# A change to a kernel

A Trainium2 kernel in Tile. Each change is traced through the code before it is run; then its result is given, and at the end why.

## The inputs

From the reference program:

~~~python
D_MODEL = 1024
BATCH = 1
SEQ = 1024
DEPTH = 1
HG_HEADS = 4
HG_DK = 128
HG_DV = 128
HG_CHUNK = 64
HG_QK_WIDTH = HG_HEADS * HG_DK
HG_V_WIDTH = HG_HEADS * HG_DV
ATT_Q_HEADS = 8
ATT_KV_HEADS = 2
ATT_GROUP = ATT_Q_HEADS // ATT_KV_HEADS
ATT_HEAD_DIM = 64
ATT_Q_WIDTH = ATT_Q_HEADS * ATT_HEAD_DIM
ATT_KV_WIDTH = ATT_KV_HEADS * ATT_HEAD_DIM
WINDOW = 128
ATT_BLOCK = 128
PROJ_SIZES = (HG_QK_WIDTH, HG_QK_WIDTH, HG_V_WIDTH, HG_V_WIDTH,
              ATT_Q_WIDTH, ATT_KV_WIDTH, ATT_KV_WIDTH, D_MODEL, D_MODEL)
PROJ_WIDTH = sum(PROJ_SIZES)
N_GROUPS = 4
EXPERTS_PER_GROUP = 8
N_EXPERTS = N_GROUPS * EXPERTS_PER_GROUP
TOP_K_IN_GROUP = 2
D_EXPERT = 512
MOE_BLOCK = 256
DN_ALPHA = (2.0 * DEPTH) ** 0.25
DN_BETA = (8.0 * DEPTH) ** -0.25
LN_EPS = 1e-5
RMS_EPS = 1e-6
NEG_INF = -1e30
kernel_name = "hybrid_hgrn2_swa_hiermoe_deepnorm"
_drawn_inputs = setup_inputs
def setup_inputs(seed: int = 0) -> dict:
    key = jax.random.key(seed)
    ks = jax.random.split(key, 20)
    n = jax.random.normal
    f32 = jnp.float32
    L = DEPTH
    return {
        "x": n(ks[0], (BATCH, SEQ, D_MODEL), f32),
        "lb_logits": 0.1 * n(ks[1], (DEPTH + 1, HG_QK_WIDTH), f32),
        "w_in": n(ks[2], (L, D_MODEL, PROJ_WIDTH), f32) * D_MODEL ** -0.5,
        "hg_norm_w": 1.0 + 0.02 * n(ks[3], (L, HG_DV), f32),
        "sinks": 0.5 * n(ks[4], (L, ATT_Q_HEADS), f32),
        "w_branch_a": n(ks[5], (L, HG_V_WIDTH, D_MODEL), f32) * HG_V_WIDTH ** -0.5,
        "w_branch_b": n(ks[6], (L, ATT_Q_WIDTH, D_MODEL), f32) * ATT_Q_WIDTH ** -0.5,
        "w_out": n(ks[7], (L, D_MODEL, D_MODEL), f32) * (D_MODEL ** -0.5 * DN_BETA),
        "ln1_g": 1.0 + 0.02 * n(ks[8], (L, D_MODEL), f32),
        "ln1_b": 0.02 * n(ks[9], (L, D_MODEL), f32),
        "router_group_w": n(ks[10], (L, D_MODEL, N_GROUPS), f32) * D_MODEL ** -0.5,
        "router_group_b": 0.01 * n(ks[11], (L, N_GROUPS), f32),
        "router_expert_w": n(ks[12], (L, D_MODEL, N_EXPERTS), f32) * D_MODEL ** -0.5,
        "router_expert_b": 0.01 * n(ks[13], (L, N_EXPERTS), f32),
        "w_exp_gate": n(ks[14], (L, N_EXPERTS, D_MODEL, D_EXPERT), f32) * D_MODEL ** -0.5,
        "w_exp_up": n(ks[15], (L, N_EXPERTS, D_MODEL, D_EXPERT), f32) * D_MODEL ** -0.5,
        "w_exp_down": n(ks[16], (L, N_EXPERTS, D_EXPERT, D_MODEL), f32) * (D_EXPERT ** -0.5 * DN_BETA),
        "ln2_g": 1.0 + 0.02 * n(ks[17], (L, D_MODEL), f32),
        "ln2_b": 0.02 * n(ks[18], (L, D_MODEL), f32),
    }
def setup_inputs(seed=0):
    import zlib
    import numpy as np
    out = dict(_drawn_inputs(seed))
    spreads = {}
    factors = {'lb_logits': 7.395,
     'hg_norm_w': 22.478,
     'sinks': 19.7,
     'router_group_b': 25.445,
     'router_expert_b': 5.706,
     'ln2_g': 8.265,
     'ln2_b': 8.349}
    for name, (base, spread) in spreads.items():
        noise = np.random.default_rng([zlib.crc32(name.encode()), seed]).standard_normal(out[name].shape)
        drawn = base * np.exp(spread * noise) if base else spread * noise
        out[name] = __import__('jax').numpy.asarray(drawn.astype(out[name].dtype))
    for name, factor in factors.items():
        out[name] = (out[name] * factor).astype(out[name].dtype)
    return out
~~~

## The kernel

This version passes the check below. Parts that the changes do not touch are left out, as marked.

~~~python
import numpy as np
import concourse.bass as bass
import concourse.tile as tile
from concourse import mybir
F32 = mybir.dt.float32
F32R = mybir.dt.float32r
I32 = mybir.dt.int32
AF = mybir.ActivationFunctionType
ALU = mybir.AluOpType
AX = mybir.AxisListType
PSUM = bass.MemoryType.PSUM
DRAM = bass.MemoryType.DRAM
T = 1024
D = 1024
NE = 32
# ... lines 16 to 20 left out
LAST = (7, 15, 23, 31)
ORDER = tuple(e for e in range(NE) if e not in LAST) + LAST
RUNS = [slice(b, b + 32) for b in range(0, 128, 32)]
LEVELS = (64, 32, 16, 8, 4, 2, 1)
def constants():
# ... lines 26 to 33 left out
    parts["slot"] = np.tile(np.arange(128)[None, :], (128, 1))
# ... lines 35 to 42 left out
    where, at, arrays = {}, 0, []
    for k, a in parts.items():
# ... lines 45 to 47 left out
        arrays.append(a)
# ... lines 49 to 51 left out
class Builder:
    S2 = {"ob", "as", "aph", "apl", "ach", "acl", "oT", "hq", "hk", "hl", "hv", "hg", "hkd", "hkT", "hqb", "hst", "hE", "hS", "hsq", "ho",
          "rxT", "rlT", "hh", "hth", "htl"}
    NQ = 18
    NX = 9
    NRAW = 14
    LA = 3
# ... lines 59 to 61 left out
    def tile(self, shape, dt, tag, bufs, name=None):
# ... lines 63 to 69 left out
    def q8(self, shape, dt=F32, name="q8"):
        return self.tile(shape, dt, "q8", self.NQ, name)
    def q4(self, shape, pair, dt=F32):
        if pair in self.pairs:
            t = self.pairs.pop(pair)[:, 1024:2048]
# ... lines 75 to 119 left out
    def setup(self):
        nc, a = self.nc, self.a
        nc.scalar.preload_act_table_set("natural_log_exp_and_others")
        self.const = self.tile([128, NCORE], F32, "base", 1, "const")
        self.mhalf = self.tile([128, 8], F32, "base", 1, "mhalf")
# ... lines 125 to 127 left out
        self.zd = dr.tile([T, D], F32, name="zd")
# ... lines 129 to 151 left out
    def split_x(self, half, raws):
        self.xh.append([])
        self.xl.append([])
        for raw in raws:
            h, l = self.halved(raw)
            self.xh[half].append(h)
            self.xl[half].append(l)
# ... lines 159 to 198 left out
    def weave(main, filler, total, start=0.0):
        fed, t = 0.0, 0.0
        for i, fn in enumerate(main):
# ... lines 202 to 204 left out
            fn()
        while t is not None:
            t = next(filler, None)
    def att_proj(self):
# ... lines 209 to 212 left out
        x0.append(self.load_x(0, 1))
        raw.append(self.wload_half(2048, 1))
# ... lines 215 to 226 left out
        def first():
            w, xs = [], self.split_x(0, x0)
            gens = [self.proj_T(w, ct, 0) for ct in range(2)]
            for j in range(4):
                next(xs)
                if j % 2 == 0:
                    w.append(self.wsplit_half(raw[j // 2]))
# ... lines 234 to 239 left out
        w = first()
# ... lines 241 to 252 left out
        for half in range(2):
# ... lines 254 to 259 left out
            vts.append(vt)
# ... lines 261 to 266 left out
    def attention(self):
        nc = self.nc
        lo, hi = slice(0, 64), slice(64, 128)
        V = {}
# ... lines 271 to 321 left out
        def turn(n, g):
            s = V.pop(("s", n, g))
# ... lines 324 to 336 left out
        def values(n, g):
            o_ps = self.bank("pa", (128, 4, 128))
            todo = [(b, p) for b, parts in V.pop(("p", n, g)) for p in parts]
            for j in range(2):
                for k, (b, p) in enumerate(todo):
                    nc.tensor.matmul(o_ps[:, 2 * j:2 * j + 2], self.av[:, b, j], p[:, 2 * j:2 * j + 2],
                                     start=k == 0, stop=k == len(todo) - 1)
# ... lines 344 to 349 left out
            if g:
                self.store_T(V.pop(("o", n)), self.obd, n)
# ... lines 352 to 358 left out
        return [fn for _, fn in sorted(groups, key=lambda t: t[0])]
# ... lines 360 to 383 left out
        self.nw = self.tile([128, 128], F32, "base", 1, "nw")
        nc.sync.dma_start(self.nw, a["norm_w"].partition_broadcast(128))
    def stream(self):
# ... lines 387 to 389 left out
        raws = [self.wload(cols.pop(0)), self.wload(cols.pop(0))]
        w = self.wsplit(raws.pop(0))
        for p in plan:
# ... lines 393 to 397 left out
            w = self.wsplit(raws.pop(0)) if raws else None
            if cols:
                raws.append(self.wload(cols.pop(0)))
# ... lines 401 to 455 left out
    def hgrn(self):
        nc = self.nc
        mm = nc.tensor.matmul
        V = {}
# ... lines 460 to 469 left out
        def load(n):
            t0 = slice(n * 128, n * 128 + 128)
            for nm, src in (("hl", self.hl[:, :, t0]), ("hk", self.hk[:, :, t0]), ("hq", self.hq[:, :, t0]),
                            ("hv", self.hv[t0].rearrange("p (h k) -> p h k", h=4)),
                            ("hg", self.hg[t0].rearrange("p (h k) -> p h k", h=4))):
                V[nm, n] = self.tile([128, 4, 128], F32, nm, 2)
                nc.sync.dma_start(V[nm, n], src)
# ... lines 477 to 503 left out
        def level(n, h, pp, shift):
            e, st = V.pop(("e", n, h)), V["st", n]
# ... lines 506 to 513 left out
            def post():
# ... lines 515 to 521 left out
            return post
# ... lines 523 to 527 left out
        def levels(n, hs):
# ... lines 529 to 531 left out
            for post in posts:
                post()
# ... lines 534 to 553 left out
        def state(n):
            kd, v, ebl = V.pop(("kd", n)), V["hv", n], V["d", n][2]
# ... lines 556 to 566 left out
        def output(n):
            st, v, qb, gt = V.pop(("st", n)), V["hv", n], V["d", n][1], V["hg", n]
# ... lines 569 to 582 left out
        def out(n):
            self.out_T(V.pop(("o", n)).rearrange("p h d -> p (h d)"), self.oad, n, "pb")
        none = lambda: None
        groups = []
        for n in range(8):
            at = 4 * n
            groups += [(at, lambda n=n: (prep_diag(n), prep_levels(n, (1, 2))), lambda n=n: levels(n, (1, 2))),
                       (at + 1, lambda n=n: prep_levels(n, (4, 8)), lambda n=n: levels(n, (4, 8))),
                       (at + 2, lambda n=n: (n < 7 and load(n + 1), prep_levels(n, (16, 32))), lambda n=n: levels(n, (16, 32))),
# ... lines 592 to 595 left out
        load(0)
# ... lines 597 to 608 left out
    def mixing_loads(self):
# ... lines 610 to 623 left out
        def load_gates(half, jt):
            self.gates[jt] = []
            for b in range(2):
                g = self.st2()
                nc.sync.dma_start(g, self.gated[8 * b + jt, :, half * 512:half * 512 + 512])
                self.gates[jt].append(g)
        return load_wab, load_o, load_gates
    def at(self, b, fn, first=False):
        d = self.stages.setdefault(b, [])
        d.insert(0 if first else len(d), fn)
    def halves(self, dst, key, raw, eng=None):
        dst[key] = self.halved(raw, eng)
    def mixing_start(self):
        load_wab, load_o, load_gates = self.loads = self.mixing_loads()
        def first():
            for j in range(4):
                load_o(-2, 0, "ba"[j // 2], j % 2)
        def second():
            for fn in self.stages.pop(-2):
                fn()
# ... lines 644 to 646 left out
        def third():
            for fn in self.stages.pop(-2):
                fn()
            load_wab(2, 1)
        return first, second, third
    def mixing(self):
# ... lines 653 to 668 left out
        wo, xr, mg, u, before = {}, {}, {}, {}, {}
        wab, ot, gates, stages, halves = self.wab, self.ot, self.gates, self.stages, self.halves
        load_wab, load_o, load_gates = self.loads
        def at(d, b, fn):
            d.setdefault(b, []).append(fn)
# ... lines 674 to 681 left out
        def branch(half, jt):
            pss = []
            h, l = wab.pop(jt)
            for b, nm in enumerate("ab"):
# ... lines 686 to 689 left out
                pss.append(ps)
# ... lines 691 to 694 left out
            def post():
                ga, gb = gates.pop(jt)
# ... lines 697 to 701 left out
            return post
        def project(b, i, c):
# ... lines 704 to 713 left out
            def post():
# ... lines 715 to 721 left out
            return post
        def norm(b, i, t, mv):
            for c in range(2):
                self.scale(t, mv, g1, b1, c)
            self.at(b + 2 * (i < 7), lambda: store(i, t))
# ... lines 727 to 729 left out
            for n, d in enumerate(batch[1]):
                fn = self.batch[n]
                if n < 2:
                    self.at(b + d, lambda fn=fn: fn(i, t))
                elif i == batch[0][-1]:
                    self.late_stages.setdefault(b + d, []).append(fn)
        def store(i, t):
            for d in (self.x1d, self.zd):
                nc.sync.dma_start(d[i * 128:i * 128 + 128, :], t)
        main = []
        for half in range(2):
            b0 = 16 * half
            for jt in range(8):
                main.append(lambda b, half=half, jt=jt: branch(half, jt))
# ... lines 744 to 747 left out
            for i in range(4 * half, 4 * half + 4):
                bi = b0 + 8 + 2 * (i % 4)
                for c in range(2):
                    main.append(lambda b, i=i, c=c: project(b, i, c))
# ... lines 752 to 757 left out
        for b in range(24, 31):
            if b != 27:
                at(before, b, lambda b: self.fetch())
        at(before, 6, lambda b: constants())
        tick, gen = 0, None
        while tick < 2 * len(main) or stages or self.late_stages:
            post = None
            if tick < 2 * len(main):
                if tick % 2 == 0:
                    for fn in before.pop(tick // 2, []):
                        fn(tick // 2)
                    gen = main[tick // 2](tick // 2)
                    next(gen)
                else:
                    post = self.run(gen)
            due = stages.get(tick, [])
            while due:
                due.pop(0)()
            stages.pop(tick, None)
            if post:
                post()
            for fn in self.late_stages.pop(tick, []):
                fn()
            self.warm(self.WARM.get(tick, 0))
            tick += 1
            if tick >= 2 * len(main) - 1:
                for _ in range(2 if tick < 2 * len(main) + 1 else 1):
                    self.fetch(True)
# ... lines 786 to 799 left out
    def small(self, n, nm, bufs=1):
        return self.tile([128] + (list(n) if isinstance(n, tuple) else [n]), F32, "r" + nm, bufs)
    BATCHES = ((0, 1), (4, 5, 6, 10, 14)), ((2, 3), (4, 5, 6, 10, 14)), ((4, 5), (2, 3, 4, 6, 7)), ((6, 7), (1, 2, 2, 3, 4))
    def router(self, batch):
        nc, vec, t = self.nc, self.nc.vector, self.small
        V = {}
# ... lines 806 to 808 left out
        def turn(i, x1):
            V["xT", i] = []
            for j in range(2):
# ... lines 812 to 816 left out
                V["xT", i].append(xT)
        def logits(i, _):
            lg = self.pa[0:36, 0:128]
            for j, xT in enumerate(V.pop(("xT", i))):
# ... lines 821 to 831 left out
        def choose():
# ... lines 833 to 847 left out
            for j in range(2):
                ms.append(first_max(em, 32, "ab"[j], eid[:, :, j:j + 1]))
# ... lines 850 to 857 left out
            sums = [self.asum]
            for k in range(n):
                new = t(32, "sum", 6)
                if sums[-1] is None:
                    vec.tensor_copy(new, asg[:, k])
                else:
                    vec.tensor_add(new, sums[-1], asg[:, k])
                sums.append(new)
            self.asum = sums[-1]
            vec.tensor_reduce(gs, ge, axis=AX.X, op=ALU.add)
            V["r"] = asg, oh, sums, gs, d
        def place():
            asg, oh, sums, gs, d = V["r"]
            b0 = batch[0]
            rk = self.pa[:, 288:288 + 32 * n].rearrange("p (n c) -> p n c", n=n)
            for k in range(n):
                nc.tensor.matmul(rk[:, k], self.c("lt"), asg[:, k], start=True, stop=sums[k] is None)
                if sums[k] is not None:
                    nc.tensor.matmul(rk[:, k], self.c("ones"), sums[k], start=False, stop=True)
            wt = self.wt[:, b0:b0 + n]
            pay = self.x4([128, n, 2, 2, 32], F32, "rpay")
            for k in range(n):
                vec.tensor_scalar(pay[:, k, :, 0], oh[:, k], self.c("tok")[:, b0 + k:b0 + k + 1], None, op0=ALU.mult)
            den = t((n, 1), "den")
            vec.tensor_scalar(den, d, ALPHA, ALPHA, op0=ALU.mult, op1=ALU.add)
            vec.tensor_mul(den, den, gs)
            vec.reciprocal(wt[:, :, 0:1], den)
            vec.tensor_mul(wt[:, :, 1:2], wt[:, :, 0:1], d)
            rr = t((n, 2, 32), "rr", 1)
            for j in range(2):
                vec.tensor_mul(rr[:, :, j], oh[:, :, j], rk)
            vec.tensor_reduce(self.rank[:, b0:b0 + n], rr, axis=AX.X, op=ALU.add)
            at = self.x4([128, n, 2, 128], F32, "rat")
            for k in range(n):
                for j in range(2):
                    vec.tensor_scalar(pay[:, k, j, 1], oh[:, k, j], wt[:, k, j:j + 1], None, op0=ALU.mult)
            for k in range(n):
                for j in range(2):
                    vec.tensor_scalar(at[:, k, j], self.c("slot"), self.rank[:, b0 + k, j:j + 1], None, op0=ALU.is_equal)
            V["t"] = at, pay
        def enter():
            at, pay = V["t"]
            for k in range(n):
                for j in range(2):
                    nc.tensor.matmul(self.table, at[:, k, j], pay[:, k, j].rearrange("p c e -> p (c e)"),
                                     start=batch[k] + j == 0, stop=batch[k] == 7 and j == 1)
        return turn, logits, choose, place, enter
    def slots(self):
        nc = self.nc
        self.xg = [self.x4(name=f"xg{i}") for i in range(2)]
        for t in self.xg:
            nc.gpsimd.memset(t, 0.0)
        self.gi = self.tile([128, 32], I32, "base", 1, "gi")
        self.tw = self.tile([128, 32], F32, "base", 1, "tw")
        nc.vector.tensor_scalar(self.gi, self.table[:, 0:32], FAR, None, op0=ALU.add)
        nc.vector.tensor_copy(self.tw, self.table[:, 32:64])
        for e in range(2):
            self.gather(e)
        self.V = {}
        for i in range(self.LA):
            self.halve(i)
        cn = self.pa[:, 416:448]
        nc.tensor.matmul(cn, self.c("ones"), self.asum, start=True, stop=True)
        mx = self.tile([128, 1], F32, "cmx", 1)
        nc.vector.tensor_reduce(mx, cn, axis=AX.X, op=ALU.max)
        self.most = self.tile([128, 1], I32, "base", 1, "cmi")
        nc.vector.tensor_copy(self.most, mx)
        self.warm(20)
    def column(self, t, e):
        x = ORDER[e]
        return t[:, x:x + 1]
    def gather(self, e):
        if e < NE:
            self.gather_rows(self.xg[e % 2], self.x1d, e)
    def gather_rows(self, to, rows, e):
        self.nc.gpsimd.indirect_dma_start(to, None, rows, bass.IndirectOffsetOnAxis(ap=self.column(self.gi, e), axis=0),
                                          bounds_check=T - 1, oob_is_err=False)
    def accumulate(self, idx, y):
        self.nc.gpsimd.indirect_dma_start(self.zd, bass.IndirectOffsetOnAxis(ap=idx, axis=0), y, None,
                                          bounds_check=T - 1, oob_is_err=False, compute_op=ALU.add)
    def first_pieces(self):
        self.pieces = []
        def gu(e):
            self.pieces.extend((e, m, kp) for m in ("w_g", "w_u") for kp in range(4))
        def d(e):
            self.pieces.extend((e, "w_d", k) for k in range(4))
        gu(0)
        for e in range(NE - 1):
            gu(e + 1)
            d(e)
# ... lines 948 to 954 stand in the diff
            return
        e, m, k = self.pieces[2 * n]
        r = self.q8([128, 2, D] if m == "w_d" else [128, 4, 512], name="er")
        ins = self.nc.sync.dma_start(r, self.a[m][ORDER[e], k // 2])
        if n >= self.DEEP:
            self.after(ins, self.fetched[n - self.DEEP])
        self.fetched.append(ins)
        self.raws[n] = r
    DEEP = 4
    def after(self, ins, other, why="order"):
        D_ = mybir.DependencyInfo(mybir.DependencyClass.Sync, mybir.DependencyReason.DATA)
        self.tc.add_manual_dep(getattr(ins, "ins", ins), getattr(other, "ins", other).name, D_, reason=why)
    def turn_x(self, e):
        nc = self.nc
        if e >= NE:
            return
        x = self.xg[e % 2]
        pss = []
        for j in range(2):
            ps = self.bank("pb", (128, 4, 128))
            for k in range(4):
                nc.tensor.transpose(ps[:, k], x[:, (4 * j + k) * 128:(4 * j + k + 1) * 128], self.c("ident"))
            pss.append(ps)
        def post():
            whole = self.whole(e, "w_g")
            xh = self.x4([128, 8, 128], F32 if whole else F32R, "xh")
            xl = None if whole else self.x4([128, 8, 128], F32R, "xl")
            for j, ps in enumerate(pss):
                if whole:
                    nc.scalar.copy(xh[:, 4 * j:4 * j + 4], ps)
                else:
                    self.split(xh[:, 4 * j:4 * j + 4], xl[:, 4 * j:4 * j + 4], ps)
            self.V["x", e] = xh, xl
            self.gather(e + 2)
        return post
    def turn_h(self, e):
        nc = self.nc
        hh = self.V.pop(("h", e))
        ps = self.bank("pb", (128, 4, 128))
        for k in range(4):
            nc.tensor.transpose(ps[:, k], hh[:, k * 128:k * 128 + 128], self.c("ident"))
        def post():
            if self.whole(e, "w_d"):
                th, tl = self.tile([128, 4, 128], F32, "hth", 2), None
                nc.scalar.copy(th, ps)
            else:
                th = self.tile([128, 4, 128], F32R, "hth", 2)
                tl = self.tile([128, 4, 128], F32R, "htl", 2)
                self.split(th, tl, ps)
            self.V["hT", e] = th, tl
        return post
    def product(self, out, xh, xl, h, l, start, stop):
        if l is None:
            self.nc.tensor.matmul(out, xh, h, start=start, stop=stop)
        else:
            self.mm3(out, xh, xl, h, l, start, stop)
    def piece(self, e, m, k):
        nc = self.nc
        part = lambda t, *i: None if t is None else t[(slice(None),) + i]
        if m == "w_d":
            th, tl = self.V["hT", e]
            if k == 0:
                self.V["d", e] = self.bank("mm"), self.bank("mm")
            if e == NE - 1:
                if k < 3:
                    return None
                todo = [(c, j) for c in range(2) for j in range(4)]
            else:
                todo = [(c, k) for c in range(2)]
            for c, j in todo:
                h, l = self.V["w", e, m, j]
                cs = slice(512 * c, 512 * c + 512)
                self.product(self.V["d", e][c], th[:, j], part(tl, j), h[:, 0, cs], part(l, 0, cs), j == 0, j == 3)
            return (lambda: self.result(e)) if k == 3 else None
        h, l = self.V.pop(("w", e, m, k))
        if k == 0:
            self.V[m, e] = self.bank("mm")
        ps = self.V[m, e]
        xh, xl = self.V["x", e]
        for i in range(2):
            self.product(ps, xh[:, 2 * k + i], part(xl, 2 * k + i), h[:, i], part(l, i), k + i == 0, k == 3 and i == 1)
        if k < 3:
            return None
        def post():
            if m == "w_g":
                hh = self.tile([128, 512], F32, "hh", 2)
                nc.scalar.activation(hh, ps, AF.Silu)
                self.V["h", e] = hh
            else:
                hh = self.V["h", e]
                nc.vector.tensor_mul(hh, hh, ps)
        return post
    def result(self, e):
        nc = self.nc
        pss = self.V.pop(("d", e))
        tw = self.column(self.tw, e)
        if e >= NE - len(LAST):
            self.finish(e, pss, tw)
            return
        y = self.x4(name="y")
        for j, ps in enumerate(pss):
            nc.scalar.activation(y[:, j * 512:j * 512 + 512], ps, AF.Copy, scale=tw)
        self.accumulate(self.column(self.gi, e), y)
    def halve(self, i):
        if i >= len(self.pieces):
            return
        raw = self.raws[i // 2]
# ... lines 1062 to 1069 stand in the diff
        self.warm(6)
        post()
        self.steps = {}
        def turn(i, fn):
            post = fn()
            self.step(i + 1, post)
        at = {p: i for i, p in enumerate(self.pieces)}
        turns = {3: [lambda: self.turn_x(1)]}
        for e in range(NE):
            g = at[e, "w_u", 3] + 4
            turns.setdefault(g, []).append(lambda e=e: self.turn_h(e))
            if e + 2 < NE:
                turns.setdefault(at[e, "w_d", 1], []).append(lambda e=e: self.turn_x(e + 2))
# ... lines 1083 to 1097 stand in the diff
        while self.steps:
            self.now = min(self.steps)
            for fn in self.steps.pop(self.now):
                fn()
    def final(self, first):
        nc = self.nc
        self.zs, self.zf, self.stores = [], {}, []
        def constants():
            self.g2 = self.bcast("ln2_g", "x4")
# ... lines 1107 to 1113 stand in the diff
            self.gather_rows(self.zf[e], self.zd, e)
        def sums(i):
            s = self.tile([128, 1], F32, "fs", 3)
            nc.scalar.activation(self.x4(name="w"), self.zs[i], AF.Copy, accum_out=s)
            return s
        def store(i):
# ... lines 1120 to 1130 stand in the diff
        if s.shape[1] == 2:
            vec.tensor_scalar(m, s[:, 0:1], s[:, 1:2], -1.0 / D, op0=ALU.add, op1=ALU.mult)
        else:
            vec.tensor_scalar(m, s, -1.0 / D, None, op0=ALU.mult)
        def square():
            nc.scalar.activation(self.x4(name="w"), z, AF.Square, bias=m, accum_out=v)
        def gain():
            self.rsqrt(v, 1.0 / D, LN_EPS / ALPHA ** 2)
            vec.scalar_tensor_tensor(z, z, m, self.g2, op0=ALU.add, op1=ALU.mult)
        def shift():
            vec.scalar_tensor_tensor(z, z, v, self.b2, op0=ALU.mult, op1=ALU.add)
            then()
        for n, fn in ((1, square), (2, gain), (4, shift)):
            self.step(self.now + n, fn)
    def finish(self, e, pss, tw):
        nc = self.nc
        z, s = self.zf[e], self.tile([128, 2], F32, "fs2", 3)
        for j, ps in enumerate(pss):
            c = slice(j * 512, j * 512 + 512)
            nc.vector.scalar_tensor_tensor(z[:, c], ps, tw, z[:, c], op0=ALU.mult, op1=ALU.add, accum_out=s[:, j:j + 1])
        def write():
            ins = nc.gpsimd.indirect_dma_start(self.a["out"], bass.IndirectOffsetOnAxis(ap=self.column(self.gi, e), axis=0), z, None,
                                               bounds_check=T - 1, oob_is_err=False)
            for other in self.stores:
                self.after(ins, other)
        self.norm2(z, s, lambda: self.step(max(self.stored, self.now), write) if self.now < self.stored else write())
    def overflow(self):
        tc, nc = self.tc, self.nc
        rv = nc.values_load(self.most[0:1, 0:1], min_val=0, max_val=T, skip_runtime_bounds_check_because="counts of T tokens")
        with tc.If(rv > 128):
            with tc.For_i(128, rv, 128):
                self.next_places()
                with tc.For_i(0, NE, 1) as e:
                    self.more(e)
    def next_places(self):
        nc, vec = self.nc, self.nc.vector
        vec.tensor_scalar(self.rank, self.rank, -128.0, None, op0=ALU.add)
        tab = self.bank("tb", (128, 64))
        for i in range(8):
            for j in range(2):
                oh = self.small(32, "ooh")
                vec.tensor_scalar(oh, self.c("low"), self.eid[:, i, j:j + 1], None, op0=ALU.is_equal)
                pay = self.small((2, 32), "opay")
                vec.tensor_scalar(pay[:, 0], oh, self.c("tok")[:, i:i + 1], None, op0=ALU.mult)
                vec.tensor_scalar(pay[:, 1], oh, self.wt[:, i, j:j + 1], None, op0=ALU.mult)
                at = self.small(128, "oat", 1)
                vec.tensor_scalar(at, self.c("slot"), self.rank[:, i, j:j + 1], None, op0=ALU.is_equal)
                nc.tensor.matmul(tab, at, pay.rearrange("p c e -> p (c e)"), start=i + j == 0, stop=i == 7 and j == 1)
        out = self.small(64, "otab", 1)
        vec.tensor_scalar(out[:, 0:32], tab[:, 0:32], FAR, None, op0=ALU.add)
        vec.tensor_copy(out[:, 32:64], tab[:, 32:64])
        nc.sync.dma_start(self.tab, out)
    def more(self, e):
        nc = self.nc
        tb = self.tile([128, 2, 1], F32, "otb", 1)
        nc.sync.dma_start(tb, self.tab.rearrange("p (c e) -> p c e", c=2)[:, :, bass.ds(e, 1)])
        ix = self.tile([128, 1], I32, "oix", 1)
        nc.vector.tensor_copy(ix, tb[:, 0])
        x = self.x4()
        nc.vector.memset(x, 0.0)
        nc.gpsimd.indirect_dma_start(x, None, self.x1d, bass.IndirectOffsetOnAxis(ap=ix, axis=0),
                                     bounds_check=T - 1, oob_is_err=False)
        xT = self.x4([128, 8, 128])
        for j in range(2):
            ps = self.bank("pb", (128, 4, 128))
            for k in range(4):
                nc.tensor.transpose(ps[:, k], x[:, (4 * j + k) * 128:(4 * j + k + 1) * 128], self.c("ident"))
            nc.scalar.copy(xT[:, 4 * j:4 * j + 4], ps)
        out = []
        for nm in ("w_g", "w_u"):
            ps = self.bank("mm")
            for k in range(8):
                w = self.st2()
                nc.sync.dma_start(w, self.a[nm][bass.ds(e, 1), k // 4].rearrange("o p i c -> (o p) i c")[:, k % 4])
                nc.tensor.matmul(ps, xT[:, k], w, start=k == 0, stop=k == 7)
            out.append(ps)
        hh = self.tile([128, 512], F32, "hh", 2)
        nc.scalar.activation(hh, out[0], AF.Silu)
        nc.vector.tensor_mul(hh, hh, out[1])
        ps = self.bank("pb", (128, 4, 128))
# ... lines 1211 to 1215 left out
        for j in range(2):
            ps = self.bank("mm")
            for k in range(4):
                w = self.st2()
                wv = self.a["w_d"][bass.ds(e, 1), k // 2].rearrange("o p i c -> (o p) i c")
# ... lines 1221 to 1224 left out
    def build(self):
        pool = self.tc.tile_pool
        with pool(name="base", bufs=1) as self.base, pool(name="dr", bufs=1, space=DRAM) as self.dr:
# ... lines 1228 to 1238 left out
            with pool(name="sb2", bufs=1, reuse_waits="tile") as self.sb, \
                    pool(name="ps2", bufs=1, space=PSUM, reuse_waits="tile") as self.ps, self.pe_order():
                groups = self.hgrn()
                for n, fn in zip((8, 6, 4), self.mixing_start()):
                    groups.insert(len(groups) - n, fn)
# ... lines 1244 to 1255 left out
def blocks(w):
    n = 2048 // w.shape[2]
    return np.ascontiguousarray(w.reshape(NE, 2, n, 128, w.shape[2]).transpose(0, 1, 3, 2, 4))
def arrays(inputs):
    f = {k: np.ascontiguousarray(v) for k, v in inputs.items()}
    return {
# ... lines 1262 to 1276 left out
        "w_d": blocks(f["w_exp_down"][0]),
# ... lines 1278 to 1292 left out
~~~

## The check

Each version is built for the chip and then run in the instruction-level simulator with its race detector on. The run must end, and the outputs must be finite and agree with the reference within bounds. A version can fail by a data race, a semaphore race, a deadlock, NaN or inf, wrong values, a read of memory that it has not written, or a refusal by the build. The simulator fills memory that was never written with NaN and refuses most reads of bytes that still belong to an earlier tile. Tile gives a tile its slot at its first write; tiles of one tag take their slots in the order in which the code first writes them, while other ready work may be reordered; a deadlock over slots is found when the kernel is built.

## Change 1, to the kernel above

~~~diff
--- before.py
+++ after.py
@@ -948,7 +948,7 @@
         d(NE - 1)
         self.raws, self.fetched = {}, []
     def whole(self, e, m):
-        return e == NE - 1 or e == NE - 2 and m != "w_d"
+        return e == NE - 1
     def fetch(self, first=False):
         n = len(self.fetched)
         if 2 * n >= len(self.pieces) or first and n >= self.NRAW:
@@ -1062,8 +1062,9 @@
         n = raw.shape[1] // 2
         raw = raw[:, n * (i % 2):n * (i % 2) + n]
         self.V[("w",) + self.pieces[i]] = (raw, None) if self.whole(*self.pieces[i][:2]) else self.halved(raw)
-    def step(self, at, fn):
-        self.steps.setdefault(int(at), []).append(fn)
+    def step(self, at, fn, urgent=False):
+        fns = self.steps.setdefault(int(at), [])
+        fns.insert(0 if urgent else len(fns), fn)
     def moe(self):
         n = len(self.pieces)
         post = self.turn_x(0)
@@ -1083,15 +1084,16 @@
         first = at[NE - len(LAST) - 1, "w_d", 3]
         self.final(first)
         for i in range(n):
-            self.halve(i + self.LA)
             self.now = i
-            for fn in self.steps.pop(i, []):
+            todo = [lambda: self.halve(i + self.LA)]
+            todo[i <= first and 1:0] = self.steps.pop(i, [])
+            for fn in todo:
                 fn()
             for fn in turns.pop(i, []):
                 turn(i, fn)
             post = self.piece(*self.pieces[i])
             if post:
-                self.step(i + 1 + (i < n - 4), post)
+                self.step(i + 1 + (i < n - 4), post, i > first)
             if i % 2 and (i > first + 1 or 2 * len(self.fetched) < first + 20):
                 for _ in range(1 if i < first + 4 else 2):
                     self.fetch()
@@ -1107,7 +1109,7 @@
             self.b2 = self.bcast("ln2_b", "x4")
         def load(i):
             z = self.q4([128, D], ("z", i // 2))
-            nc.sync.dma_start(z, self.zd[i * 128:i * 128 + 128, :])
+            nc.gpsimd.dma_start(z, self.zd[i * 128:i * 128 + 128, :])
             self.zs.append(z)
         def rows(e):
             self.zf[e] = self.q4([128, D], ("zf", e // 2))
@@ -1120,11 +1122,11 @@
             self.stores.append(nc.sync.dma_start(self.a["out"][i * 128:i * 128 + 128, :], self.zs[i]))
         self.step(first - 1, constants)
         for i in range(8):
-            self.step(first + 3 + 2 * (i // 2), lambda i=i: load(i))
-            self.step(first + 18 + 2.4 * i, lambda i=i: self.step(self.now + 1, lambda s=sums(i): self.norm2(self.zs[i], s, lambda: store(i))))
+            self.step(first + 3 + i // 2, lambda i=i: load(i))
+            self.step(first + 17 + 2.4 * i, lambda i=i: self.step(self.now + 1, lambda s=sums(i): self.norm2(self.zs[i], s, lambda: store(i))))
         for j in range(len(LAST)):
-            self.step(first + 4 + j, lambda j=j: rows(NE - len(LAST) + j))
-        self.stored = int(first + 18 + 2.4 * 7) + 6
+            self.step(first + 7 + j, lambda j=j: rows(NE - len(LAST) + j))
+        self.stored = int(first + 17 + 2.4 * 7) + 6
     def norm2(self, z, s, then):
         nc, vec = self.nc, self.nc.vector
         m, v = self.tile([128, 1], F32, "fm", 4), self.tile([128, 1], F32, "fv", 4)
~~~

### Trace

1. The diff, hunk by hunk.
 - `whole`: experts at order 30, gate and up, now go through `halved`, and their x is split into `xh`/`xl` (tag behind `x4`).
 - `step`: gains `urgent`, which inserts at the front of a step's list.
 - `moe` loop: past `first`, the due steps run before `halve(i + LA)`; up to `first`, after it. `self.now` is set earlier.
 - Posts of `piece` are urgent when `i > first`.
 - `load`: the `zd` load moves from the sync queue to gpsimd.
 - `final`: z loads at `first + 3 + i // 2`, norms from `first + 17`, rows from `first + 7`, `stored` one less. These touch q8 slots (through `q4`), x4, `fs`, `fm`, `fv`.

2. Real numbers. `pieces` is `gu(0)` (8), then 12 per e, then `d(31)`: n = 8 + 31·12 + 4 = 384. `first = at[27, "w_d", 3]` = 7 + 12·28 = 343. After it: gu(29) 344..351, d(28) 352..355, gu(30) 356..363, d(29) 364..367, gu(31) 368..375, d(30) 376..379, d(31) 380..383.

3. The slice `todo[i <= first and 1:0]`. For i ≤ 343 it is `todo[1:0]`, which inserts behind the halve; for i > 343 it is `todo[False:0]`, which inserts in front. The lambda holds `i` but runs in the same trip, so it halves the right piece. `halve` as printed does not read `now`. Closed.

4. Does the gpsimd load see every accumulate? `result(27)` is posted from piece 343 at step 345 (`i + 1 + (i < n - 4)`) and emits the last `accumulate`. The first loads are at 346, later in code, and `zd` is a Tile DRAM tile, so read-after-write gets a completion wait. The Trainium skill's DMA page says two DMAs on one queue are not ordered and that the completion semaphore is the ordering; Tile's dependency supplies it. The operand is a plain F32 copy, legal from gpsimd. Closed.

5. Rows and first use. `rows` for 28, 29, 30, 31 run at 350, 351, 352, 353. `finish(28)` is the post of piece 355, at 357. `finish(29)` is at 369. Every `zf[e]` is written before its use. `write` is held to `stored` = int(376.8) + 6 = 382, while z7 stores at 376 + 1 + 4 = 381. Closed.

6. Slots of tag q8, `NQ = 18`. A raw (`q8`, two pieces each), each z pair and each zf pair take one. `q4` gives the second of a pair `[:, 1024:2048]` of the first. The body of `halved` is left out. A halved piece needs 2 × 1024 words per partition, one q8 slot's worth. Four such pieces would not fit among nine x4 slots beside `xg` and `xh`/`xl`, so q8 is taken as their tag; this is an inference.

7. Fetches by hand. For i ≤ 344 a fetch needs `2 * len(self.fetched) < 363`, so `fetched` stops at 182 (raws 0..181). At 345, one: raw 182. At 347, two: 183, 184. At 349: 185, 186. At 351: 187, 188. At 353: 189, 190.

8. Tiles held, counting only those whose release needs something later in code. A halved piece's slot goes once its matmul has run, so allocated halves are left out.
 - 346: z pair 0; after `halve(349)` raws 175..182 = 8; total 9.
 - 347: z pair 1; raws 175..184 = 10; total 12.
 - 348: z pair 2; raw 175 done; 9 + 3 = 12.
 - 349: z pair 3; raws 176..186 = 11; total 15.
 - 350: zf pair 14 is taken, then `halve(353)` finishes raw 176: 10 + 5 = 15.
 - 351: `halve(354)`, then two fetches: raws 177..188 = 12; 12 + 5 = 17.
 - 352: the steps go first, so `rows(30)` takes zf pair 15: 12 + 4 + 2 = 18. Then `halve(355)` asks for a slot.

9. Did the old order have the same count? Old z pairs were taken at 346, 348, 350, 352 and zf pairs at 347, 349. Before the halve at 352 the total was 12 + 3 + 2 = 17; `halve(355)` took the 18th and freed raw 177, and only then came the last z pair (11 + 6 = 17). At 353 the old fetches would reach 13 + 6 = 19, but raws 178..181 (gu(30)) were whole, and their matmuls freed them without any later q8 tile. So the old code fits with nothing to spare, and both protections are removed here: the halve before the steps, and the whole gu(30).

10. Can one of the 18 be freed without `halve(355)`?
 - Raw 177 waits for `halve(355)` itself. Raws 178..183 and 188 wait for later halves, whose q8 tiles come after in the tag's order.
 - Raws 184..187 (gu(31)) are whole, released by matmuls into `self.bank("mm")`. Those banks follow gu(30)'s banks in first-write order, and gu(30)'s matmuls need halves 356..363, all behind 355. Not free.
 - zf pairs 14 and 15 are held to `write`, at 382 or later, after all stores. Pair 14 also needs `finish(28)`, hence piece 355.
 - z pairs 0..3: could norms of z0 and z1 run early, since they need no q8 tile? `norm2` takes `m, v = self.tile([128, 1], F32, "fm", 4), ...`. For expert 28 it is called at 357 and writes `m` from `s`, the `accum_out` of `finish(28)`, which needs the product of piece 355. For z0 `norm2` is called at 361. Tag `fm` is first written in code order, so z0's `m` stands behind 28's `m`, which stands behind half 355. Also 28's Square (358) writes its `w` before z0's sums (360) in the x4 order. No z pair is released.

11. The cycle: half 355 needs a q8 slot; a z slot needs z0's `m`; that needs 28's `m`; that needs piece 355; that needs half 355. Reordering does not help, since first writes within a tag keep code order. Were a halved piece's space shared over a raw in q8, the 354 tile would still be held and the row at 352 would block instead.

12. Remaining places. x4 at 354: g2, b2, two `xg`, `xh`/`xl` of 30 make 6 of 9, with gu(29)'s pair finished by piece 351; this closes. `turn_x` and `product` agree on gu(30): `whole(30, "w_g")` is False, so `xl` exists and `l` is not None. Urgent posts only move ahead within one step, and the piece they finish was emitted in an earlier trip; no name is read before it is set.

13. Weighing. No race or unwritten read was found. The one fault is the exhausted q8 tag at step 352, met while slots are assigned in the build, on any schedule, provided halves live in q8 as step 6 infers. The forecast is a slot deadlock found when the kernel is built; the remaining doubt is the unseen body of `halved`.

Verdict before the run: it deadlocks (chance of passing: 14 in 100).

### Result

The version deadlocked.

~~~text
DeadlockException: Deadlock detected!
Tile hl_12923 (needed by I-12924, InstTensorCopy from kernel.py::90) is waiting for a slot of tag 'q8' of pool 'base' (bufs=18); all of that tag's slots are held by er_12574, er_12607, er_12641, er_12672, er_12692, er_12829, er_12855, er_12857, er_12886, er_12888, er_12915, er_12917, z_12831, z_12843, z_12859, z_12874, zf_12890, zf_12919.
If the tiles on a line above must be live at the same time, raise bufs= for their tag or give some of them another tag.
  line 1292, in kernel: with tile.TileContext(nc) as tc:
~~~

## Trying a fix

Steps 8 to 11 found this fault: at trip 352 `rows(30)` takes the 18th `q8` slot before `halve(355)` asks. The message's twelve `er`, four `z` and two `zf` tiles match raws 177..188 and six pairs; `hl_12923` is that half. Trip 353 would overrun too, so the fetch pace must drop.

~~~diff
--- before.py
+++ after.py
@@ -1096,5 +1096,5 @@
                 self.step(i + 1 + (i < n - 4), post, i > first)
             if i % 2 and (i > first + 1 or 2 * len(self.fetched) < first + 20):
-                for _ in range(1 if i < first + 4 else 2):
+                for _ in range(2 if first + 4 <= i < first + 6 else 1):
                     self.fetch()
         while self.steps:
~~~

Only trip 347 fetches twice. From there one raw comes every two trips and one is released, so 10 raws stay held after each fetch. With six pairs that is 16 of 18, and each half finds a slot; earlier matmuls free the halves. Raw 191 arrives at trip 361, before use. All `z` and `zf` times stay. Remaining risks are another tag, such as `x4`, and wrong values that the deadlock hid. Chance of passing: 84 in 100.

The patched version passed the check.

The run confirms that the patched version builds and agrees with the reference; it was not run on a chip. The patch cures the fault for the check and keeps every hunk of the change. It gives up fetch lead: raw 191 comes at 361 instead of 355. "so the fetch pace must drop" is too strong: restoring the old order of halve and steps together with the old `whole`, or taking the `z` pairs late enough, might also do; neither was tried. No other place to mend shows.

## Why change 1 failed

The rule is stated in the check above: a tile gets its slot at its first write, in code order per tag. The half whose completion frees a raw therefore needs a slot left over when it asks, or a holder that is freed without that half. Before the change the lines were protected by asking for `halve(355)` ahead of the last z pair, and by the whole gu(30), whose raws were freed without a later `q8` tile.

On a chip. The build stops while the instructions are being ordered, so no program exists and nothing reaches a chip.

The trace in hindsight. The forecast of the trace was right. Step 8 decided it: "12 + 4 + 2 = 18. Then `halve(355)` asks for a slot" matches the held list. Step 10 also holds.

Step 6 rested on the left-out body of `halved`; the message settles that `hl` is in `q8`, though not the size guessed for it. Step 10's claim that raws 184..187 cannot go early leans on the unprinted body of `bank`, in that the `mm` banks must be tiles of one tag. Step 9's view that whole gu(30) also protected the old kernel at 353 was not run separately. The last sentence of step 11 does not hold: with one tile shared by both halves of a raw, `halve(355)` would ask for no new slot, so it could run and free raw 177 for the row at 352. The failing build did not test step 12's x4 count; the patched version passed with those x4 lines unchanged.

To carry over. When a change moves long-lived tiles earlier, or in front of a request for the same tag, recount that tag's holders at each step in code order. Leave one slot for the request whose completion frees the others, unless some holder is freed without it.
